# A change to a kernel

A Trainium2 kernel in raw Bass. Each change is traced through the code before it is run; then its result is given, and at the end why.

## The inputs

From the reference program:

~~~python
D_MODEL = 1024
BATCH = 1
SEQ = 1024
DEPTH = 1
DEC_BATCH = 8
DEC_SEQ = 1
PAST_LEN = 1024
PAGE_SIZE = 128
HEAD_DIM = 64
H_A = 8
KV_A = 2
G_A = H_A // KV_A
H_B = 8
WINDOW_A = 128
DILATIONS = ((128, 1), (512, 4), (2048, 16))
WINDOW_B = 2048
BLOCK = 128
BAND = 128
ROT_DIM = HEAD_DIM // 4
ROPE_THETA = 500000.0
Q_A = H_A * HEAD_DIM
K_A = KV_A * HEAD_DIM
Q_B = H_B * HEAD_DIM
D_MIX = Q_A + Q_B
D_IN = Q_A + 2 * K_A + 3 * Q_B
SPLITS = (Q_A, Q_A + K_A, Q_A + 2 * K_A, Q_A + 2 * K_A + Q_B, Q_A + 2 * K_A + 2 * Q_B)
PEER_HEADS = 8
PEER_QDIM = 256
N_KEYS = 128
N_EXPERTS = N_KEYS * N_KEYS
PEER_TOPK = 16
PEER_CHUNK = 128
EPS = 1e-6
kernel_name = 'hymba_swa_sink_dilated_peer_step'
_drawn_inputs = setup_inputs
def setup_inputs(seed: int = 0) -> dict:
    key = jax.random.key(seed)
    ks = jax.random.split(key, 17)
    nrm = lambda k, shape, scale: scale * jax.random.normal(k, shape, jnp.float32)
    w_a_buf = min(WINDOW_A, PAST_LEN)
    w_b_buf = min(WINDOW_B, PAST_LEN)
    return {
        'x_prompt': nrm(ks[0], (BATCH, SEQ, D_MODEL), 1.0),
        'x_sample': nrm(ks[1], (DEC_BATCH, DEC_SEQ, D_MODEL), 1.0),
        'cache_swa_kv': nrm(ks[2], (DEPTH, DEC_BATCH, w_a_buf, 2, KV_A, HEAD_DIM), 1.0),
        'cache_dil_kv': nrm(ks[3], (DEPTH, DEC_BATCH, w_b_buf, 2, H_B, HEAD_DIM), 1.0),
        'attn_norm': 1.0 + nrm(ks[4], (DEPTH, D_MODEL), 0.02),
        'w_in': nrm(ks[5], (DEPTH, D_MODEL, D_IN), D_MODEL ** -0.5),
        'sinks': nrm(ks[6], (DEPTH, H_A), 0.5),
        'out_norm_a': 1.0 + nrm(ks[7], (DEPTH, Q_A), 0.02),
        'out_norm_b': 1.0 + nrm(ks[8], (DEPTH, Q_B), 0.02),
        'w_out': nrm(ks[9], (DEPTH, D_MIX, D_MODEL), D_MIX ** -0.5),
        'ffn_norm': 1.0 + nrm(ks[10], (DEPTH, D_MODEL), 0.02),
        'peer_w_q': nrm(ks[11], (DEPTH, D_MODEL, PEER_HEADS * PEER_QDIM), D_MODEL ** -0.5),
        'peer_sub_keys': nrm(ks[12], (DEPTH, PEER_HEADS, 2, N_KEYS, PEER_QDIM // 2), (PEER_QDIM // 2) ** -0.5),
        'peer_u': nrm(ks[13], (DEPTH, N_EXPERTS, D_MODEL), D_MODEL ** -0.5),
        'peer_v': nrm(ks[14], (DEPTH, N_EXPERTS, D_MODEL), PEER_HEADS ** -0.5),
        'final_norm': 1.0 + nrm(ks[15], (D_MODEL,), 0.02),
    }
def setup_inputs(seed=0):
    import zlib
    import numpy as np
    out = dict(_drawn_inputs(seed))
    spreads = {}
    factors = {'sinks': 6.324,
     'out_norm_a': 10.429,
     'out_norm_b': 10.375,
     'ffn_norm': 10.481,
     'final_norm': 8.112}
    for name, (base, spread) in spreads.items():
        noise = np.random.default_rng([zlib.crc32(name.encode()), seed]).standard_normal(out[name].shape)
        drawn = base * np.exp(spread * noise) if base else spread * noise
        out[name] = jnp.asarray(drawn.astype(out[name].dtype))
    for name, factor in factors.items():
        out[name] = (out[name] * factor).astype(out[name].dtype)
    return out
~~~

## The kernel

This version passes the check below. Parts that the changes do not touch are left out, as marked.

~~~python
import math
from contextlib import ExitStack
import concourse.bass as bass
from concourse import mybir
F32 = mybir.dt.float32
U32 = mybir.dt.uint32
I32 = mybir.dt.int32
ALU = mybir.AluOpType
ACT = mybir.ActivationFunctionType
AX_X = mybir.AxisListType.X
P = 128
D = 1024
NT = 8
NS = 8
# ... lines 15 to 18 left out
KEYS = 128
# ... lines 20 to 29 left out
GROUPS = ((0,), (1, 2), (3, 4), (5, 6), (7, SAMPLE))
ORDER = tuple(t for g in GROUPS for t in g)
OI = {t: i for i, t in enumerate(ORDER)}
RING = 7
ROWS = 3
NEAR = 3
WIDE = 264
# ... lines 37 to 42 left out
EARLY = 1
HELD = [("kva", 0)] + [x for x in PARTS if x[0] not in ("kva", "kb")]
# ... lines 45 to 60 left out
def width_of(group):
    return sum(rows_of(t) for t in group)
def prompt_of(group):
    return tuple(t for t in group if t != SAMPLE)
def projection_stages(g):
    out, later = [], []
    def ripe(now):
        for item in [x for x in later if x[0] <= now]:
            out.append(item[1])
# ... lines 70 to 73 left out
    for c, half in PARTS:
        if c == CHUNKS[0] and half:
            out += [("xm", g, 0), ("xr", g, 0)]
        for t in GROUPS[g]:
            out.append(("z", (c, half), t))
            now += 1
            ripe(now)
            if half:
                later.append((now + 1, ("ze", c, t)))
# ... lines 83 to 121 left out
        after = first[i + 1] if i + 1 < len(first) else [None, None]
# ... lines 123 to 125 left out
def ranking_stages(g):
# ... lines 127 to 146 left out
    for h in range(HEADS):
        one, other = ranks(h), scores(h + 1) if h + 1 < HEADS else []
        while one or other:
            if len(one) >= len(other):
                out.append(one.pop(0))
            else:
                out.append(other.pop(0))
# ... lines 154 to 165 left out
PHASES.append((ranking_stages(LAST) + [(kind, 0, 0) for kind in ("sr0", "sr1", "sr2", "sr3", "sge", "sgd")],))
# ... lines 167 to 185 left out
def times_of(s):
# ... lines 187 to 191 left out
    if kind == "z":
        return (("PE", 1.9 if a[0] == "kva" else 3.6),)
    if kind == "ze":
        return (("ACT", 0.7),) + ((("DVE", 1.7),) if a != "vb" else ())
    if kind == "o":
        return (("PE", 7.2),)
    if kind == "r0":
        return (("DVE", 3.4),)
    return {
        "xq": (("ACT", 1.4),), "xg": (("DVE", 2.7),), "xm": (("PE", 2.6 * len(GROUPS[a] if kind == "xm" else ())),),
        "xr": (("DVE", 3.4),), "zt": (("PE", 0.5 if a == "kva" else 1.8),),
        "zv": (("ACT", 0.35 if a == "kva" else 0.65),),
        "s": (("PE", 0.8 if first else 0.6 + 0.25 * n),), "sm": (("DVE", 1.9 if first else 1.3 + 0.14 * n),),
        "se": (("ACT", 1.4 if first else 1.3 + 0.12 * n),), "p": (("PE", 0.9 if first else 0.8 + 0.4 * n),),
        "pe": (("ACT", 0.5 if first else 0.9 + 0.12 * n),), "v": (("PE", 0.7 if first else 0.7 + 0.3 * n),),
        "vd": (("DVE", 0.6),), "vo": (("ACT", 0.6),),
        "n1": (("ACT", 1.5),), "n2": (("DVE", 2.9),), "n3": (("ACT", 1.3),), "nt": (("PE", 3.3),), "ng": (("ACT", 2.4),),
        "ox": (("DVE", 1.35),), "os": (("ACT", 1.3),), "on": (("DVE", 2.9),), "oh": (("DVE", 1.4),),
        "ht": (("PE", 3.3),), "hv": (("ACT", 1.3),),
        "q": (("PE", 3.0 if len(group) == 1 else 4.0),), "qe": (("ACT", 0.4),), "k": (("PE", 0.45 * max(len(group), 2)),),
        "qt": (("PE", 0.7),), "qc": (("ACT", 0.4),),
        "ke": (("ACT", 0.4),), "r1": (("DVE", 2.4),), "r2": (("DVE", 2.0),), "r3": (("DVE", 2.1),),
        "ge": (("ACT", 0.3),), "gd": (("DVE", 0.9),),
        "sin": (("DVE", 2.2),), "smul": (("DVE", 2.7 if b == 0 else 1.6),), "ssc": (("PE", 1.6),),
        "ssm": (("DVE", 2.6),), "sse": (("ACT", 1.2),), "ssd": (("DVE", 1.5),), "spr": (("PE", 1.5),),
        "spe": (("ACT", 1.0),), "spv": (("PE", 2.4),), "sod": (("DVE", 2.0),), "sfo": (("PE", 1.8),),
# ... lines 218 to 220 left out
def merged(queues):
    queues = [list(q) for q in queues]
    spread = (1.0, SPREAD)
    def work(q):
        return sum(time for s in q for _, time in times_of(s))
    total = [work(q) for q in queues]
    out = []
    while any(queues):
        i = max((i for i, q in enumerate(queues) if q), key=lambda i: -(1.0 - work(queues[i]) / total[i]) * spread[i])
        out.append(queues[i].pop(0))
# ... lines 231 to 234 left out
def filled(first, second):
# ... lines 236 to 238 left out
        at = places_in(line)
        inputs.update({n: inputs_of(n, line, at) for n in range(len(line))})
    ends, free, next_ = ({}, {}), {}, [0, 0]
    def begin(i):
        n = next_[i]
        ready = max([ends[i][m] + HOP for m in known[i][n]], default=0.0)
        return max(ready, free.get(times_of(lines[i][n])[0][0], 0.0))
    while next_[0] < len(first) or next_[1] < len(second):
# ... lines 247 to 255 left out
        for on, time in times_of(lines[i][n]):
            now = free[on] = max(now, free.get(on, 0.0)) + time
        ends[i][n] = now
        next_[i] += 1
        out.append(lines[i][n])
# ... lines 261 to 263 left out
def inputs_of(n, stages, places):
# ... lines 265 to 268 left out
    def last(*kinds):
        return [m for m in range(n) if stages[m][0] in kinds][-1:]
    def items(k, back):
        before = [m for m in range(n) if stages[m][0] == k]
# ... lines 273 to 275 left out
    if kind == "z":
        return at("xg", b, 0) + last("ze") + ([] if early else last("sm") + last("ox"))
    if kind == "ze":
        return at("z", (a, 1), b) + last("zt") + at("xr", GROUP_OF[b], 0)
    if kind == "zt":
        if early:
            return at("ze", a, b) + last("zv")
        return at("ze", a, b) + items("zv", 2) + last("pe") + last("hv") + last("ng")
    if kind == "zv":
        return at("zt", a, b)
    if kind == "s":
        return (last("zv") + last("ze") if b == 0 else []) + items("sm", two) + items("vo", two) + last("ox")
    if kind == "sm":
        return at("s", a, b) + items("p", two) + (last("z") + last("nt") + last("ht") if b == 0 else [])
    if kind == "se":
        return at("sm", a, b)
    if kind == "p":
        return at("se", a, b) + items("pe", two) + (items("vo", 2) if a == 0 else []) + (last("zv") + last("hv") + last("ng") if b == 0 else [])
    if kind == "pe":
        return at("p", a, b) + items("v", two) + (last("z") if b == 0 else [])
# ... lines 296 to 301 left out
    if kind == "q":
        return last("hv") + last("ke") + last("vo")
    if kind == "qe":
        return at("q", a, b) + last("k")
    if kind == "qt":
        return at("qe", a, b)
    if kind == "qc":
        return at("qt", a, b) + last("k")
# ... lines 310 to 315 left out
    if kind == "ge":
        return last("r1")
    if kind == "gd":
        return at("ge", a, b)
    return {
        "xq": last("nt") + (last("v") if a % 2 else []), "xg": at("xq", a, 0),
        "xm": last("xq") + (last("vo") if a != EARLY else []), "xr": last("xm"),
        "n1": last("vo") + last("so") + last("p"), "n2": last("n1"), "n3": last("n2"), "nt": last("n3") + last("pe"),
        "ng": last("nt"), "o": last("ng") + last("ox") + last("sm"), "ox": last("o"), "os": last("ox") + last("nt"),
        "on": last("os"), "oh": last("on"), "ht": last("oh") + last("ng") + last("hv"), "hv": last("ht"),
        "sin": last("v") + last("oh") + last("n3"), "ssc": last("smul") + last("sm"), "ssm": last("ssc"), "sse": last("ssm"),
        "ssd": last("sse"), "spr": last("ssd") + last("ng"), "spe": last("spr"), "spv": last("spe"), "sod": last("spv"),
        "sfo": last("sod"), "so": last("sfo"), "sr0": last("ke"), "sge": last("sr1"), "sgd": last("sge"),
    }.get(kind, [])
def weights_of(n):
# ... lines 331 to 340 left out
    for chunk in chunks:
        if chunk in W_AT and W_AT[chunk][1]:
            b, i = W_AT[chunk]
            out.append(AT[user_of(W_LOADS[b][i - 1])])
    return out
def user_of(chunk):
    kind, g, part = chunk
    if kind == "in":
        return "z", part, GROUPS[max(g, EARLY)][-1]
    if kind == "out":
        return "o", GROUPS[g][-1], part[0]
    return "k", g, 2 * part + 1
BASE = [s for phase in PHASES for s in (filled(*phase) if phase[-1] == projection_stages(EARLY) else merged(phase))]
AT = places_in(BASE)
ENGINES = ("PE", "ACT", "DVE")
LINES = {"PE": ("weigh",), "ACT": ("gate", "diag", "seed", "final"), "DVE": ("weigh", "final", "dot")}
URGENT = {"gate": 0.4, "seed": 0.55, "diag": 0.5, "weigh": 0.6, "final": 0.7, "dot": 1.0}
PACE = 2.75
PE_BIAS = -1.0
# ... lines 360 to 365 stand in the diff
S_SETS = 4
class Planner:
    def __init__(self):
        self.on_pe = {}
        self.order = {e: [] for e in ENGINES}
        self.free = dict.fromkeys(ENGINES, 0.0)
        self.parts = {e: [(n, i, time) for n, s in enumerate(BASE) for i, (on, time) in enumerate(times_of(s)) if on == e]
                      for e in ENGINES}
        self.inputs = [inputs_of(n, BASE, AT) for n in range(len(BASE))]
        self.weights = [weights_of(n) for n in range(len(BASE))]
        self.frees = [m for x in self.weights for m in x]
        self.base = dict.fromkeys(ENGINES, 0)
        self.part_end, self.begins = {}, {}
        self.given = {}
        for n, s in enumerate(BASE):
            if s[0] == "r3":
                self.given.update({(t, s[2]): n for t in s[6]})
            if s[0] == "gd":
                self.given.update({("g", t, s[2]): n for t in GROUPS[s[1]]})
            if s[0] == "sgd":
                self.given[SAMPLE, 0] = n
        self.picks = {(e, k): self.pick_line(e, k) for e in ENGINES for k in LINES[e]}
        self.pick = dict.fromkeys(self.picks, 0)
        self.ends = {}
# ... lines 390 to 395 stand in the diff
        if s[0] == "ze" and s[1] in ("kb", "vb"):
            return 1.4 if s[1] == "vb" else 0.7
        if s[0] == "ht":
            return 1.4
        if s[0] in ("n1", "oh") and s[1] == 0:
            return 11.0
        if s[0] in ("smul", "spv"):
            return 0.9
        return 0.0
    def deadlines(self):
        self.by = []
        cost = [sum(time for on, time in times_of(s) if on != "ACT") for s in BASE]
        marks = [(self.given[0, 0], 0)]
        for t in ORDER[1:]:
            p = [p for p in range(PLACES) if pick_u(p) is not None and tile_of(pick_u(p)) == t][0]
            for h in range(HEADS if t != SAMPLE else 1):
                n = self.given[t, h]
                if n > marks[-1][0]:
                    marks.append((n, max(p + TOPK * h - 10, 1)))
        total = [sum(cost[:n + 1]) for n, _ in marks]
        i = 0
        self.by = [0.0] * (marks[0][0] + 1)
        while i + 1 < len(marks):
            j = max(range(i + 1, len(marks)), key=lambda j: (total[j] - total[i]) / (marks[j][1] - marks[i][1]))
            done = 0.0
            for n in range(marks[i][0] + 1, marks[j][0] + 1):
                done += cost[n]
                self.by.append(marks[i][1] + (marks[j][1] - marks[i][1]) * done / (total[j] - total[i]))
            i = j
        self.by += [PLACES] * (len(BASE) - len(self.by))
        for n, p in marks[1:]:
            reach = {n: 0.0}
            for m in range(n, -1, -1):
                if m in reach:
                    own = sum(time + HOP for _, time in times_of(BASE[m]))
# ... lines 431 to 434 left out
    def pick_line(self, e, k):
        places = [p for p in range(PLACES) if pick_u(p) is not None]
        finals = [final_at(p) for p in places if final_at(p) is not None]
        if k == "dot":
            return [("dot", p, 1.31) for p in places]
        if k == "weigh":
            return [("weigh", p, 1.85 if e == "PE" else 1.36) for p in places]
# ... lines 442 to 449 left out
    def ready_stage(self, e):
        if self.base[e] == len(self.parts[e]):
            return None
        n, i, _ = self.parts[e][self.base[e]]
# ... lines 454 to 473 left out
        if BASE[n][0] == "r3":
            for t in BASE[n][6]:
                if OI[t] >= SLOTS and ("fsum", ORDER[OI[t] - SLOTS]) not in self.ends:
# ... lines 477 to 481 left out
        if BASE[n][0] == "ox":
# ... lines 483 to 485 left out
            elif t >= ROWS:
                if ("frows", t - ROWS) not in self.ends:
                    return None
                ready = max(ready, self.ends["frows", t - ROWS] + 2 * FETCH)
        return ready
    def ready_pick(self, e, line):
        while self.pick[e, line] < len(self.picks[e, line]):
            kind, p, _ = self.picks[e, line][self.pick[e, line]]
            if kind == "dot":
                return self.landed.get(p)
            if kind == "gate":
                if ("dot", p) not in self.ends:
# ... lines 498 to 501 left out
                if self.on_pe[p] and u[0] == "f":
                    return max(self.ends["seed", p], self.ends["dot", p]) if ("seed", p) in self.ends else None
                return None if at is None else max(at, self.ends["dot", p])
            if kind == "seed":
                if p not in self.on_pe:
                    return None
                if not self.on_pe[p]:
                    self.pick[e, line] += 1
                    continue
# ... lines 511 to 514 left out
                if older and len([q for q in self.on_pe if self.on_pe[q] and q < p]) >= DIAGS:
                    if ("weigh", older[0]) not in self.ends:
                        return None
                    at = None if at is None else max(at, self.ends["weigh", older[0]])
                return at
            if kind == "fsum":
                mine = [q for q in range(PLACES) if pick_u(q) is not None and tile_of(pick_u(q)) == p]
                if any(("weigh", q) not in self.ends for q in mine):
                    return None
                return max(self.ends["weigh", q] for q in mine)
            if kind == "fsq":
                return self.ends.get(("fsum", p))
            if kind == "fscale":
                return self.ends.get(("fsq", p))
            if kind == "frows":
                return self.ends.get(("fscale", p))
            gate = self.ends.get(("gate", p))
            if gate is None:
                return None
            if self.on_pe[p] != (e == "PE" or kind == "diag"):
                self.pick[e, line] += 1
                continue
            if kind == "diag":
                return gate
            if e == "PE":
                t = tile_of(pick_u(p))
                if OI[t] and ("fsum", ORDER[OI[t] - 1]) not in self.ends:
                    return None
                free = self.ends["fsum", ORDER[OI[t] - 1]] if OI[t] else 0.0
                return max(free, self.ends["diag", p]) if ("diag", p) in self.ends else None
            return gate
        return None
    def share(self, p, at):
# ... lines 548 to 550 left out
        waits = {"PE": 0.5, "DVE": 0.0}
        for q in range(max(p - RING, 0), p):
            if q in self.on_pe and ("weigh", q) not in self.ends:
                waits["PE" if self.on_pe[q] else "DVE"] += 1.85 if self.on_pe[q] else 1.36
        for q in range(p, min(p + RING, PLACES)):
            if pick_u(q) is not None and ("dot", q) not in self.ends and self.landed.get(q, at + 1.0) <= at:
                waits["DVE"] += 1.31
        for e in waits:
            waits[e] += max(self.free[e], at)
# ... lines 560 to 562 left out
        self.on_pe[p] = waits["PE"] + PE_BIAS <= waits["DVE"]
    def send(self):
# ... lines 565 to 574 left out
        ready = max(ready, self.part_end[key] + (HOP if u[0] == "f" else 12.0))
        if self.sent < RING:
            if self.sent < len(HELD):
                last = AT["z", HELD[self.sent], GROUPS[EARLY][-1]]
                if (last, 0) not in self.part_end:
                    return False
                ready = max(ready, self.part_end[last, 0] + HOP)
        else:
            done = self.ends.get(("weigh", self.gathers[self.sent - RING]))
            if done is None:
                return False
            ready = max(ready, done + HOP)
        self.pool = ready + POOL
        if p % 40 == 20 and p < 80:
            self.others.append((ready, 11.0))
        for job in sorted(j for j in self.others if j[0] <= ready):
            self.dma = max(self.dma, job[0]) + job[1]
            self.others.remove(job)
        self.dma = max(self.dma, ready + 1.3) + (DMA8 if u[0] == "f" else DMA8 + 1.33)
# ... lines 594 to 599 stand in the diff
                pass
            best = None
            for e in ENGINES:
                stage = self.ready_stage(e)
                now = self.free[e]
                first = None
                if stage is not None:
                    n = self.parts[e][self.base[e]][0]
                    first = (max(now, stage), 0 if self.by[n] <= self.place() else 2, "stage")
                for line in LINES[e]:
                    pick = self.ready_pick(e, line)
                    if pick is not None:
                        other = (max(now, pick), URGENT[line], line)
                        first = other if first is None else min(first, other)
                if first is not None and (best is None or first[:2] < best[0][:2]):
                    best = (first, e)
# ... lines 616 to 621 stand in the diff
                self.begins.setdefault(n, at)
                self.part_end[n, i] = self.free[e] = at + time
                if i + 1 == len(times_of(BASE[n])):
                    us = self.transfers_of(n) + 2.6 * self.frees.count(n)
                    if us:
                        self.others.append((at + time + 0.5, us))
                self.order[e].append(("stage", n))
            else:
                kind, p, time = self.picks[e, what][self.pick[e, what]]
                if kind == "dot":
                    self.share(p, at + time + GATE_PE)
                if kind == "gate" and self.on_pe[p] and pick_u(p)[0] == "f":
                    time = GATE_PE
                self.pick[e, what] += 1
# ... lines 636 to 641 stand in the diff
        n = self.pick["DVE", "dot"]
        return self.picks["DVE", "dot"][n][1] if n < len(self.picks["DVE", "dot"]) else PLACES
    def engine_order(self, e):
        out, n = [], 0
        for kind, x in self.order[e]:
            if kind == "stage":
                out += [("stage", BASE[m]) for m in range(n, x + 1)]
                n = x + 1
            else:
                out.append((kind, x))
        return out + [("stage", s) for s in BASE[n:]]
    def in_time(self):
        at = [(self.part_end[n, len(times_of(s)) - 1], 0, n, ("stage", s)) for n, s in enumerate(BASE)]
        latest = 0.0
        for p in range(PLACES):
            latest = max(latest, self.ends.get(("dot", p), latest))
            at.append((latest, 1, p, ("place", p)))
        for t in ORDER:
            at.append((self.ends["frows", t], 2, t, ("final", t)))
            at.append((self.ends["frows", t] + RELOAD, 3, t, ("reload", t)))
# ... lines 662 to 666 left out
Z_ITEMS = [(s[1][0], s[2]) for s in BASE if s[0] == "z" and s[1][1]]
# ... lines 668 to 674 left out
PICKS = [p for p in range(PLACES) if pick_u(p) is not None]
ENTRY = {p: i for i, p in enumerate(PICKS)}
PE_PLACES = [p for p in PICKS if ON_PE[p]]
PE_ORD = {p: i for i, p in enumerate(PE_PLACES)}
# ... lines 679 to 681 left out
def pe_through(t):
    upto = [p for p in PE_PLACES if OI[tile_of(pick_u(p))] <= OI[t]]
    return len(upto), sum(tile_of(pick_u(p)) == t for p in upto)
def build(nc, x_all, xT_all, cache_swa, cache_dil, w_in, sinks, w_out, w_q, keys, peer_uv, ident, gain_cols,
          ffn_gain, final_gain, rope_cs, mask_b, mask_a, mask_sb, mask_sa, iota16, eye8, eye_tok, head_mask, h_rows,
          y_p, y_s, swa_p, dil_p, swa_s, dil_s):
    with ExitStack() as ctx:
        def sb(name, shape, dt=F32):
            return ctx.enter_context(nc.sbuf_tensor(name, shape, dt))
# ... lines 691 to 697 left out
        def scratch(name, shape):
            return nc.dram_tensor(name, shape, F32, kind="Internal").ap()
# ... lines 700 to 713 left out
        S = sb("S", [P, D + 256])
# ... lines 715 to 718 left out
        maskB = sb("maskB", [P, D])
        maskA = sb("maskA", [P, 256])
        hgain = sb("hgain", [P, D])
# ... lines 722 to 724 left out
        qTs = sb("qTs", [P, WIDE])
        qrow = sb("qrow", [P, 2 * KEYS])
# ... lines 727 to 730 left out
        idn = sb("idn", [P, P])
# ... lines 732 to 756 left out
        topif = sb("topif", [P, 2, 2, TOPK])
        cand = sb("cand", [P, 136])
        candv = sb("candv", [P, 2, TOPK])
        candp = sb("candp", [P, 2, TOPK], U32)
        candh = sb("candh", [P, 2, 2, TOPK], U32)
        candf = sb("candf", [P, 2, 2, TOPK])
        onehot = sb("onehot", [P, 2, TOPK, TOPK])
        sel = sb("sel", [P, 2, 2, TOPK])
        gsub = sb("gsub", [P, 3, TOPK])
        gexp = sb("gexp", [P, 3, TOPK])
        gsum = sb("gsum", [P, 3])
        dots = sb("dots", [P, RING])
        cube = sb("cube", [P, RING])
        half = sb("half", [P, RING])
        bent = sb("bent", [P, RING])
        wv = sb("wv", [P, RING])
        sidx = sb("sidx", [64, TOPK], U32)
        sgate = sb("sgate", [64, TOPK])
        idxT = sb("idxT", [P, NS], U32)
        gateT = sb("gateT", [P, NS])
        wz = sb("wz", [P, NS, 8])
        ones = sb("ones", [P, 2])
        s_sink = sb("s_sink", [64, 1])
        s_small = sb("s_small", [64, 9])
        rtmp = onehot[:, 0, :, :].rearrange("p a b -> p (a b)").rearrange("p (i n) -> p i n", i=4)
        rest = wbuf[:, 2:4, :].rearrange("p b n -> p (b n)")
        PTf = PT[:, :, :].rearrange("p b n -> p (b n)")
        qTf = qT[:, :, :, :].rearrange("p s b n -> p (s b n)")
        zbuf = [o_all[:, 512 * i:512 * i + 512] for i in range(2)]
        early_zbuf = [hb[:, 1, 512 * i:512 * i + 512] for i in range(2)]
        xT_flat = {t: T[:, GROUP_OF[t] % 2, GROUPS[GROUP_OF[t]].index(t) * D:(GROUPS[GROUP_OF[t]].index(t) + 1) * D]
                   for t in range(NT)}
        xT_flat[SAMPLE] = xT8[:, :]
        xT = {t: x.rearrange("p (k n) -> p k n", k=KD) for t, x in xT_flat.items()}
        hT = [T[:, g % 2, 0:KD * width_of(group)].rearrange("p (k n) -> p k n", k=KD)
              for g, group in enumerate(GROUPS)]
        def squares_of(t):
            R = rows_of(t)
            if GROUP_OF[t] == EARLY:
                buf = hb[:, 2, :] if t == GROUPS[EARLY][0] else accs[:, 2, :]
                return buf.rearrange("p (k n) -> p k n", k=KD)
            buf = PTf if GROUPS[GROUP_OF[t]].index(t) % 2 and t != SAMPLE else S
            return buf[:, (D if t == SAMPLE else 0):(D if t == SAMPLE else 0) + KD * R].rearrange("p (k n) -> p k n", k=KD)
        def x2_of(t):
# ... lines 801 to 805 left out
        def sums_of(g, j):
            return (pA if g == EARLY else pM)[:, 2 * j:2 * j + 2]
# ... lines 808 to 847 left out
        acc = pb("acc", [P, D])
# ... lines 849 to 851 left out
        pA = pb("pA", [P, 512])
        c_in = sem("c_in")
        c2_in = sem("c2_in")
# ... lines 855 to 901 left out
        q_ev = sem("q_ev")
# ... lines 903 to 905 left out
        k_ev = sem("k_ev")
# ... lines 907 to 943 left out
        Z_UPTO = [sum(len(CHUNKS) * len(GROUPS[i]) for i in range(g + 1)) for g in range(len(GROUPS))]
        ZT_UPTO = [sum(4 * sum(t != SAMPLE for t in GROUPS[i]) for i in range(g + 1))
                   for g in range(len(GROUPS))]
        def stores_of(slot, x):
            return sum(ZBUF[y] % 2 == slot and (y[1] == SAMPLE or y[0] == "kb" or y == ("kva", NT - 1))
# ... lines 949 to 951 left out
        def _(sp):
            def chunk_of(part):
                c, half = part
                w = COLS[c][1]
                c0 = KD * sum(COLS[x][1] for x in CHUNKS[:CHUNKS.index(c)]) + 4 * w * half
# ... lines 957 to 981 left out
            for b in range(4):
                for i in range(len(W_LOADS[b]) - 1):
# ... lines 984 to 987 left out
                    next_load.setdefault(at, []).append((b, i + 1))
# ... lines 989 to 1027 left out
            def wait_zbuf(g):
                last = Z_ITEMS[Z_UPTO[g] - 1]
                for slot in range(2):
                    need(sp, zb_out[slot], 16 * stores_of(slot, last))
# ... lines 1032 to 1104 left out
            for dst, src in ((idn[:, :], ident), (gcol[:, :, :], gain_cols)):
# ... lines 1106 to 1115 left out
            for dst, src in ((maskB[:, :], mask_b), (maskA[:, :], mask_a), (sink[:, :], sinks.broadcast_to([P, HEADS])),
                             (hgain[:, :], ffn_gain.broadcast_to([P, D])), (iota[:, :], iota16),
                             (e8[:, :, :], eye8), (tok8[:, :], eye_tok), (hrow[:, :], h_rows), (fgain[:, :], final_gain.broadcast_to([P, D]))):
                sp.dma_start(dst, src).then_inc(c2_in, 16)
            for r in range(NS):
                sp.dma_start(s_sink[r * 8:r * 8 + 8, :], sinks.rearrange("a h -> h a")).then_inc(c2_in, 16)
# ... lines 1122 to 1124 left out
            for what, s in PLAN_SP:
                if what == "stage":
# ... lines 1127 to 1167 left out
                elif what == "final":
                    store_y(s)
                elif what == "reload":
# ... lines 1171 to 1184 left out
        def _(pool):
            def ring_slot_free(entry):
# ... lines 1187 to 1189 left out
                last = PICKS[entry - RING]
                if ON_PE[last]:
                    pool.wait_ge(v_pe, PE_ORD[last] + 1)
                else:
                    pool.wait_ge(v_dve, DVE_ORD[last] + 1)
# ... lines 1195 to 1210 left out
            for p in PICKS:
                u = pick_u(p)
                if u == ("s", 0):
                    pool.wait_ge(sx_in, 32 * HEADS)
                    pool.wait_ge(h_out, 16)
                    pool.wait_ge(c2_in, 16 * (9 + NS))
# ... lines 1217 to 1222 left out
        def _(pe):
            seen = {"ze": 0, "zv": 0, "ox": 0, "hv": 0, "ng": 0, "ke": 0, "sm": 0, "pe": 0, "vo": 0}
            def z(part, t):
# ... lines 1226 to 1245 left out
                for k in range(4):
                    m = pe.matmul((acc if g == EARLY else pS)[0:R, 512 * (i % 2):512 * (i % 2) + w],
                                  xT[t][:, 4 * half + k, :], weights[:, k * w:(k + 1) * w], start=(half == 0 and k == 0),
                                  stop=(half == 1 and k == 3), skip_group_check=True)
# ... lines 1250 to 1260 left out
            def z_transposes(c, t):
# ... lines 1262 to 1273 left out
                for b in range(1 if c == "kva" else 4):
                    m = pe.transpose(out[:, b * P:(b + 1) * P], src[:, b * P:(b + 1) * P], idn[:, :])
# ... lines 1276 to 1304 left out
            def prob_transposes(t, a):
# ... lines 1306 to 1311 left out
                if t == 0:
                    need(pe, a_o, A - 1)
                    pe.transpose(pT[:, 512 * par:512 * par + P], S[:, 640 * par:640 * par + P], idn[:, :])
                    pe.transpose(pT[:, 512 * par + P:512 * par + 2 * P], S[:, 640 * par + 256:640 * par + 384],
                                 idn[:, :]).then_inc(a_t, 1)
                    return
                need(pe, a_te, A)
                for k in range(blocks_of(t)):
                    pe.transpose(pT[:, k * P:(k + 1) * P], S[:, k * P:(k + 1) * P], idn[:, :])
                for k in range(2):
                    m = pe.transpose(pM[:, 256 + k * P:256 + (k + 1) * P], S[:, D + k * P:D + (k + 1) * P], idn[:, :])
# ... lines 1323 to 1340 left out
            def norm_transposes(t):
# ... lines 1342 to 1344 left out
                for k in range(KD):
                    m = pe.transpose(pT[:, k * P:k * P + R], S[0:R, k * P:(k + 1) * P], idn[0:R, 0:R])
# ... lines 1347 to 1360 left out
            def h_transposes(t):
# ... lines 1362 to 1365 left out
                for k in range(KD):
                    m = pe.transpose(pT[:, k * P:k * P + R], h_of(t)[:, k * P:(k + 1) * P], idn[0:R, 0:R])
                m.then_inc(h_t, 1)
            def queries(g, i):
# ... lines 1370 to 1373 left out
                if i == 0:
                    pe.wait_ge(h_T, sum(len(x) for x in GROUPS[:g + 1]))
                    pe.wait_ge(a_o, HEADS)
                need(pe, k_ev, n)
                for k in range(KD):
                    m = pe.matmul(pA[:, 0:width_of(GROUPS[g])], wbuf[:, b, k * 256 + i % 2 * P:k * 256 + (i % 2 + 1) * P],
                                  hT[g][:, k, :], start=(k == 0), stop=(k == KD - 1))
                m.then_inc(q_mm, 1)
            def first_queries(h):
                b, j = W_AT["q", 0, h]
                pe.wait_ge(wt_in[b], 16 * (j + 1))
                if h == 0:
                    pe.wait_ge(h_T, len(GROUPS[0]))
                    pe.wait_ge(a_o, HEADS)
                need(pe, k_ev, 2 * h)
                for k in range(KD):
                    m = pe.matmul(pA[:, 0:256], hT[0][:, k, :], wbuf[:, b, k * 256:(k + 1) * 256],
                                  start=(k == 0), stop=(k == KD - 1))
                m.then_inc(q_mm, 2)
# ... lines 1393 to 1399 stand in the diff
                pe.wait_ge(q_ev, 2 * h + 2)
                for side in range(2):
                    m = pe.matmul(pA[:, KEYS * side:KEYS * (side + 1)], qTs[:, P * side:P * (side + 1)],
                                  keysT[:, h % 2, side, :], start=True, stop=True)
                m.then_inc(k_mm, 2)
            def key_scores(g, i):
                n = 16 * g + i
                head = i // 2
                if i % 2 == 0:
                    pe.wait_ge(keys_in[head % 2], 16 * (HEADS // 2 * g + head // 2 + 1))
                pe.wait_ge(q_ev, n + 1)
                for t in GROUPS[g]:
                    s, R = PLACE_IN_GROUP[t], rows_of(t)
                    m = pe.matmul(pA[0:R, s * P:(s + 1) * P], qTs[:, columns(t)], keysT[:, head % 2, i % 2, :], start=True, stop=True)
                m.then_inc(k_mm, 1)
            def sample_scores():
                pe.wait_ge(s_mul, NS)
                need(pe, a_max, seen["sm"])
                pe.transpose(pS[0:64, 0:P], s_sc[:, 0, :], idn[:, :])
                pe.transpose(pS[0:64, P:2 * P], s_sc[:, 1, :], idn[:, :])
                pe.transpose(pS[0:64, 256:264], s_scn[0:8, 0, :], idn[0:8, 0:8])
                pe.transpose(pS[0:64, 512:640], s_sc[:, 2, :], idn[:, :])
                pe.transpose(pS[0:64, 640:648], s_scn[0:8, 1, :], idn[0:8, 0:8]).then_inc(s_sT, 1)
            def sample_probs():
                pe.wait_ge(s_prob, 1)
                need(pe, n_T, seen["ng"])
                i64 = idn[0:64, 0:64]
# ... lines 1427 to 1431 left out
            def sample_pv(r):
                c = slice(64 * r, 64 * r + 64)
                last = r == NS - 1
# ... lines 1435 to 1440 left out
                pe.matmul(pS[0:64, 0:512], s_pT[:, 1, c], s_v[r][:, 1, :], start=False, stop=last)
                pe.matmul(pS[0:64, 512:640], s_pT[:, 2, c], s_vA[r], start=False, stop=last).then_inc(s_pv, 1)
            def sample_fold():
                pe.wait_ge(s_dg, 1)
                pe.wait_ge(c2_in, 16 * (9 + NS))
                for half in range(2):
                    m = pe.matmul(pT[0:8, half * 512:(half + 1) * 512], tok8[:, :],
                                  s_od[:, half * 512:(half + 1) * 512], start=True, stop=True)
                m.then_inc(s_fold, 1)
            def weigh(p):
                u, entry = pick_u(p), ENTRY[p]
                t = tile_of(u)
                upto, own = pe_through(t)
                first, last = PE_ORD[p] == upto - own, PE_ORD[p] == upto - 1
                if first:
                    if PE_ORD[p] == 0:
                        pe.wait_ge(z_ev, Z_UPTO[EARLY])
                    need(pe, f_acc, OI[t])
                pe.wait_ge(d_set, PE_ORD[p] + 1)
                if u[0] == "s":
                    w, R = wz[:, u[1], :], NS
                else:
                    w, R = diag[:, PE_ORD[p] % DIAGS, :], P
                for side in range(2):
                    m = pe.matmul(acc[0:R, side * 512:(side + 1) * 512], w,
# ... lines 1466 to 1472 stand in the diff
                kind = s[0]
                if kind == "xm":
                    square_sums(s[1])
                elif kind == "z":
                    z(s[1], s[2])
                elif kind == "zt":
                    z_transposes(s[1], s[2])
                elif kind == "s":
                    scores(s[1], s[2])
                elif kind == "p":
                    prob_transposes(s[1], s[2])
                elif kind == "v":
                    values(s[1], s[2])
                elif kind == "nt":
                    norm_transposes(s[1])
                elif kind == "o":
                    out_projection(s[1], s[2])
                elif kind == "ht":
                    h_transposes(s[1])
# ... lines 1492 to 1512 left out
        def _(act):
            seen = {"z": 0, "nt": 0, "s": 0, "v": 0, "p": 0, "r1": 0}
            def copy(out, in_, scale=1.0):
                return act.activation(out, in_, ACT.Copy, scale=scale)
# ... lines 1517 to 1523 left out
            def z_out(c, t):
                i, R, w = ZI[c, t], rows_of(t), COLS[c][1]
                src = (acc if GROUP_OF[t] == EARLY else pS)[0:R, 512 * (i % 2):512 * (i % 2) + w]
# ... lines 1527 to 1529 left out
                if c == "vb" and t != SAMPLE:
                    copy(VB[:, t, :], src, g).then_inc(z_ev, 1)
# ... lines 1532 to 1535 left out
                need(act, zt_mm, sum(x in ZT for x in older))
                need(act, zb_out[j % 2], 16 * sum(
                    (x[1] == SAMPLE or x[0] == "kb" or x == ("kva", NT - 1)) and ZBUF[x] % 2 == j % 2 for x in older))
                if c == "qa":
                    copy(dst[0:R, :].rearrange("p (b a d) -> p a b d", a=2, b=4),
                         src.rearrange("p (a b d) -> p a b d", a=2, b=4), g).then_inc(z_ev, 1)
                elif c == "kva" and t != SAMPLE:
                    if t >= NEAR:
                        need(act, a_pv, seen["v"])
                    copy(vA[:, t % NEAR, :], src[:, P:256], g)
                    copy(dst[:, 0:P], src[:, 0:P], g).then_inc(z_ev, 1)
                else:
                    copy(dst[0:R, 0:w], src, g).then_inc(z_ev, 1)
            def z_transposed(c, t):
                i = ZT[c, t]
                act.wait_ge(zt_mm, i + 1)
                if c == "kva":
                    if t >= NEAR:
                        need(act, a_s, seen["s"])
                    copy(kTA[:, t % NEAR, :], turned_at(c, t)[:, 0:P]).then_inc(zt_ev, 1)
# ... lines 1556 to 1563 left out
                copy(out, turned_at(c, t).rearrange("p (b n) -> p b n", b=4)).then_inc(zt_ev, 1)
# ... lines 1565 to 1574 left out
            def probs_out(t, a):
# ... lines 1576 to 1579 left out
                if t == 0:
                    need(act, a_pv, A - 1)
                    copy(PT[:, 5 * par:5 * par + 2, :], pT[:, 512 * par:512 * par + 256].rearrange(
# ... lines 1583 to 1585 left out
                for b0, b1 in halves_of(blocks_of(t)):
                    copy(PT[:, b0:b1, :], pT[:, b0 * P:b1 * P].rearrange("p (b n) -> p b n", b=b1 - b0))
                copy(PT[:, 8:10, :], pM[:, 256:512].rearrange("p (b n) -> p b n", b=2)).then_inc(a_te, 1)
            def head_out(t, a):
# ... lines 1590 to 1599 left out
                copy(o_all[:, 512 + p * P + par * HD:512 + p * P + par * HD + HD], src[:, 0:64], arden[:, b, 0:1])
                copy(o_all[:, p * HD + par * 256:p * HD + par * 256 + HD], src[:, 64:128],
# ... lines 1602 to 1612 left out
            def norm_scale(t):
# ... lines 1614 to 1616 left out
                for half in range(2):
                    c = slice(512 * half, 512 * half + 512)
                    m = copy(S[0:R, c], o_all[0:R, c], rsn[0:R, half:half + 1])
                m.then_inc(n_s, 1)
            def norm_gain(t):
                g, R = GROUP_OF[t], rows_of(t)
                act.wait_ge(n_t, OI[t] + 1)
                for k in range(KD):
                    m = copy(hT[g][:, k, columns(t)], pT[:, k * P:k * P + R], gcol[:, 1, k:k + 1])
# ... lines 1626 to 1629 left out
                need(act, n_t, seen["nt"])
                act.activation(S[0:R, 0:D], x2_of(t), ACT.Square, accum_out=ssh[0:R, 0:1]).then_inc(o_sq, 1)
            def h_transposed(t):
                g, R = GROUP_OF[t], rows_of(t)
                act.wait_ge(h_t, OI[t] + 1)
                for half in range(2):
                    m = copy(hT[g][:, 4 * half:4 * half + 4, columns(t)],
                             pT[:, 512 * half:512 * half + 512].rearrange("p (b n) -> p b n", b=4)[:, :, 0:R])
                m.then_inc(h_T, 1)
            def query_out(g, i):
                n = 16 * g + i
                act.wait_ge(q_mm, n + 1)
                need(act, k_mm, n)
                w = width_of(GROUPS[g])
                copy(qTs[:, 0:w], pA[:, 0:w]).then_inc(q_ev, 1)
            def first_rows_out(h):
                act.wait_ge(q_mm, 2 * h + 2)
                need(act, q_t, h)
                copy(qrow[:, :], pA[:, 0:256]).then_inc(q_row, 1)
# ... lines 1649 to 1655 stand in the diff
                slot = 2 * h % SC_SLOTS
                copy(sc[:, slot:slot + 2, 0:P], pA[:, 0:256].rearrange("p (s n) -> p s n", s=2)).then_inc(k_ev, 2)
            def scores_out(g, i):
                n = 16 * g + i
                act.wait_ge(k_mm, n + 1)
                need(act, r_top, n // 2 - 1)
                slot = n % SC_SLOTS
                full = P * len(prompt_of(GROUPS[g]))
                m = copy(sc[:, slot, 0:full], pA[:, 0:full])
                if SAMPLE in GROUPS[g]:
                    m = copy(s_rows[:, KEYS * i:KEYS * (i + 1)], pA[0:NS, full:full + P])
                m.then_inc(k_ev, 1)
            def gate_exp(g, h):
                act.wait_ge(r_sub, seen["r1"])
                n = len(prompt_of(GROUPS[g]))
                act.activation(gexp[:, 0:n, :], gsub[:, 0:n, :], ACT.Exp).then_inc(r_exp, 1)
            def sample_gate_exp():
                act.wait_ge(sr_sub, 1)
                act.activation(gexp[0:64, 1, :], gsub[0:64, 1, :], ACT.Exp).then_inc(sr_exp, 1)
# ... lines 1675 to 1679 left out
            def sample_pT():
                act.wait_ge(s_bT, 1)
                act.wait_ge(s_zero, 1)
                for k in range(3):
                    copy(s_pT[:, k, :].rearrange("p (r x) -> p r x", x=72)[:, :, 0:8],
                         pT[:, 64 * k:64 * k + 64].rearrange("p (r x) -> p r x", x=8))
                copy(s_pTn[0:8, :, :], pT[0:8, 192:320].rearrange("p (s n) -> p s n", s=2)).then_inc(s_bTe, 1)
# ... lines 1687 to 1694 left out
            def seed(p):
# ... lines 1696 to 1699 left out
                copy(diag[:, i % DIAGS, :], idn[:, :], g)
            def pick_gate(p):
# ... lines 1702 to 1707 left out
                if not seeded:
                    copy(half[:, c], x, gate_of(u))
# ... lines 1710 to 1714 left out
            def spread(p):
# ... lines 1716 to 1718 left out
                if u[0] == "s":
                    if u[1] == 0:
                        act.wait_ge(c2_in, 16 * (9 + NS))
                    copy(wz[:, u[1], :], e8[:, u[1], :], w).then_inc(d_set, 1)
                    return
                copy(diag[:, i % DIAGS, :], diag[:, i % DIAGS, :], w).then_inc(d_set, 1)
# ... lines 1725 to 1729 left out
            for what, s in PLAN_OF["ACT"]:
                if what != "stage":
                    {"gate": pick_gate, "seed": seed, "diag": spread, "fsq": final_squares}[what](s)
                    continue
# ... lines 1734 to 1777 left out
        def _(dve):
# ... lines 1779 to 1832 left out
            def maxima(t, a):
                A, par, h = 8 * t + a, a % 2, a // 2 + 4 * (a % 2)
                b = par if t == 0 else 0
                if A == 0:
                    dve.wait_ge(c2_in, 16 * (9 + NS))
# ... lines 1838 to 1843 left out
                if t == 0:
                    need(dve, a_t, A - 1)
                    base = 640 * par
                    dve.tensor_tensor_reduce(S[:, base:base + P], pS[:, 512 * par:512 * par + P], maskB[:, 7 * P:],
# ... lines 1848 to 1850 left out
                else:
                    need(dve, a_t, A)
                    n = blocks_of(t) * P
                    dve.tensor_tensor_reduce(S[:, 0:n], pS[:, 0:n], maskB[:, D - n:], 0.125, NEG, ALU.add, ALU.max,
# ... lines 1855 to 1886 left out
            def h_rows(t):
# ... lines 1888 to 1891 left out
                dve.scalar_tensor_tensor(h_of(t), x2_of(t), rsh[0:R, 0:1], hgain[0:R, :], ALU.mult,
# ... lines 1893 to 2046 left out
            def dot(p):
# ... lines 2048 to 2059 left out
                dve.wait_ge(g_w, e + 1)
                D_()
                dve.scalar_tensor_tensor(accs[:, t % ROWS, :], uv_ring[:, e % RING, D:2 * D], wv[:, e % RING:e % RING + 1],
                                         accs[:, t % ROWS, :], ALU.mult, ALU.add).then_inc(v_dve, 1)
            def final_sum(t):
                i, R = OI[t], rows_of(t)
                upto, own = pe_through(t)
                if t == SAMPLE:
                    dve.wait_ge(x_in[i % ROWS], 16 * (i // ROWS + 1))
                dve.wait_ge(v_pe, upto)
                D_()
                dve.tensor_tensor(accs[0:R, i % ROWS, :], accs[0:R, i % ROWS, :], acc[0:R, :], ALU.add).then_inc(f_acc, 1)
            def final_scale(t):
                i, R = OI[t], rows_of(t)
                dve.wait_ge(f_sq, i + 1)
                rsqrt(rsf[0:R, :], ssf[0:R, :], D, R, 1)
            def final_rows(t):
                i, R = OI[t], rows_of(t)
                D_()
                dve.scalar_tensor_tensor(accs[0:R, i % ROWS, :], accs[0:R, i % ROWS, :], rsf[0:R, 0:1], fgain[0:R, :],
                                         ALU.mult, ALU.mult).then_inc(f_y, 1)
            dve.memset(ss[:, :], 1.0)
            dve.memset(ones[:, :], 1.0).then_inc(x_rs, 1)
            of_picks = {"dot": dot, "weigh": weigh, "fsum": final_sum, "fscale": final_scale, "frows": final_rows}
            for what, s in PLAN_OF["DVE"]:
                if what != "stage":
                    of_picks[what](s)
                    continue
                kind = s[0]
                if kind == "xg":
                    x_gain(s[1])
                elif kind == "xr":
                    x_scale(s[1])
                elif kind == "ze":
                    rope(s[1], s[2])
                elif kind == "sm":
                    maxima(s[1], s[2])
                elif kind == "vd":
                    denominators(s[1], s[2])
                elif kind == "n2":
                    norm(s[1])
                elif kind == "ox":
                    residual(s[1])
                elif kind == "on":
# ... lines 2104 to 2140 left out
def tables(np):
# ... lines 2142 to 2145 left out
    def log_count(dist, branches):
        c = sum(((dist >= 0) & (dist <= w) & (dist % d == 0)).astype(np.int64) for w, d in branches)
# ... lines 2148 to 2157 left out
    mask_sa = np.concatenate([np.zeros((64, P)), new], axis=1)
# ... lines 2159 to 2173 left out
def kernel(x_prompt, x_sample, cache_swa_kv, cache_dil_kv, attn_norm, w_in, sinks, out_norm_a, out_norm_b,
# ... lines 2175 to 2203 left out
    for name in _INS:
        a = np.ascontiguousarray(arrays[name])
        feeds[f"in_{name}"] = a
        args.append(nc.dram_tensor(f"in_{name}", a.shape, mybir.dt.from_np(a.dtype), kind="ExternalInput").ap())
    for name, shape in _OUTS:
        args.append(nc.dram_tensor(f"out_{name}", shape, F32, kind="ExternalOutput").ap())
    build(nc, *args)
    r = run_bass_kernel_spmd(nc, [feeds], core_ids=[0]).results[0]
    got = [np.asarray(r[f"out_{name}"]) for name, _ in _OUTS]
# ... lines 2213 to 2215 left out
~~~

## The check

Each version is built for the chip and then run in the instruction-level simulator with its race detector on. The run must end, and the outputs must be finite and agree with the reference within bounds. A version can fail by a data race, a semaphore race, a deadlock, NaN or inf, wrong values, a read of memory that it has not written, or a refusal by the build. The simulator fills memory that was never written with NaN and refuses most reads of bytes that still belong to an earlier tile.

## Change 1, to the kernel above

~~~diff
--- before.py
+++ after.py
@@ -360,6 +360,7 @@
 RELOAD = 8.0
 GATE_PE, GATE_DVE = 1.15, 1.45
 DIAGS = 6
+SPELL, BUSY, FILL, WARM_ONE = 3.4, 2.2, 0.8, 0.43
 DMA8 = 2.55
 POOL = 1.4
 FETCH = 12.0
@@ -390,6 +391,7 @@
         self.landed, self.sent, self.dma, self.pool = {}, 0, 0.0, 0.0
         self.gathers = [p for p in range(PLACES) if pick_u(p) is not None]
         self.others = []
+        self.spells = []
         self.deadlines()
     def transfers_of(self, n):
         s = BASE[n]
@@ -594,6 +596,13 @@
         self.landed[p] = self.dma + 1.6
         self.sent += 1
         return True
+    def warm_up(self, at):
+        gap = at - self.free["PE"]
+        recent = sum(min(b, at) - max(a, at - SPELL) for a, b in self.spells[-40:] if b > at - SPELL)
+        n = int(min(BUSY - recent, FILL * gap) / WARM_ONE)
+        if ("dot", 0) in self.ends and n > 0:
+            self.order["PE"].append(("warm", n))
+            self.spells.append((self.free["PE"], self.free["PE"] + n * WARM_ONE))
     def plan(self):
         while True:
             while self.send():
@@ -616,6 +625,9 @@
             if best is None:
                 break
             (at, _, what), e = best
+            if e == "PE":
+                self.warm_up(at)
+                begun = at
             if what == "stage":
                 n, i, time = self.parts[e][self.base[e]]
                 self.base[e] += 1
@@ -636,6 +648,8 @@
                 self.ends[kind, p] = at + time + HOP
                 self.free[e] = at + time
                 self.order[e].append((kind, p))
+            if e == "PE":
+                self.spells.append((begun, self.free[e]))
         assert self.sent == len(self.gathers) and all(self.base[e] == len(self.parts[e]) for e in ENGINES)
         return self.on_pe
     def place(self):
@@ -1393,7 +1407,7 @@
             def first_query_transposes(h):
                 pe.wait_ge(q_row, h + 1)
                 for side in range(2):
-                    m = pe.transpose(pA[:, 256 + P * side:256 + P * (side + 1)], qrow[:, P * side:P * (side + 1)], idn[:, :])
+                    m = pe.transpose(pA[:, P * side:P * (side + 1)], qrow[:, P * side:P * (side + 1)], idn[:, :])
                 m.then_inc(q_t, 1)
             def first_key_scores(h):
                 pe.wait_ge(keys_in[h % 2], 16 * (h // 2 + 1))
@@ -1466,7 +1480,14 @@
                                   uv_ring[:, entry % RING, D + side * 512:D + (side + 1) * 512],
                                   start=first, stop=last, skip_group_check=True)
                 m.then_inc(v_pe, 1)
+            def warm(n):
+                pe.wait_ge(c2_in, 16 * (9 + NS))
+                for _ in range(n):
+                    pe.matmul(pA[:, 256:512], idn[:, :], hgain[:, 0:256], start=True, stop=True, skip_group_check=True)
             for what, s in PLAN_OF["PE"]:
+                if what == "warm":
+                    warm(s)
+                    continue
                 if what == "weigh":
                     weigh(s)
                     continue
@@ -1649,7 +1670,7 @@
             def first_queries_out(h):
                 act.wait_ge(q_t, h + 1)
                 need(act, k_mm, 2 * h)
-                copy(qTs[:, 0:256], pA[:, 256:512]).then_inc(q_ev, 2)
+                copy(qTs[:, 0:256], pA[:, 0:256]).then_inc(q_ev, 2)
             def first_scores_out(h):
                 act.wait_ge(k_mm, 2 * h + 2)
                 need(act, r_top, h - 1)
~~~

### Trace

1. The hunks in order.
 - A constant line adds `SPELL, BUSY, FILL, WARM_ONE`.
 - `Planner.__init__` gains `self.spells`.
 - `warm_up(at)` appends `("warm", n)` to `order["PE"]`.
 - `plan` calls it for PE picks and sets `begun`. After the pick, `plan` appends the spell.
 - `first_query_transposes` now writes `pA[:, 0:256]` instead of `pA[:, 256:512]`.
 - PE gets `warm(n)`: a wait on `c2_in` for 272, then n matmuls into `pA[:, 256:512]` from `idn` and `hgain[:, 0:256]`. The PE loop dispatches it.
 - `first_queries_out` reads `pA[:, 0:256]`.

2. Planner arithmetic. `at` is `max(free, ready)`, so `gap >= 0`. With an empty history and a gap of 2 us, `min(2.2, 1.6)/0.43` gives n = 3. With a gap of 0, n = 0 and nothing is appended. With `recent` above 2.2 the value is negative or truncates to 0, and `n > 0` rejects it. n is at most 5. `begun` is set under the same `e == "PE"` test that later reads it, and `e` does not change in between. `self.free["PE"]` is not advanced, so the existing choice of picks is unchanged.

3. Does `engine_order` carry the new kind? For `kind != "stage"` it runs `out.append((kind, x))`, so `("warm", 3)` survives, and only stages move `n`. `in_time` reads `part_end` and `ends`, never `order`. The lines that build `PLAN_OF` are left out. The PE loop tests "warm" before `kind = s[0]`, so an integer is never subscripted.

4. Can a warm block land within an accumulation group of bank pA? `start=True` clears the written bits of the whole 2 KiB bank in all four quadrants, which the Trainium skill's PSUM page states for `first_mm`. `first_queries` runs k = 0..7 inside one call, `queries` likewise, and key scores are single start/stop matmuls. Warm blocks stand only between plan items. The groups that span plan items are z (two halves, in `acc` or `pS`) and weigh (`acc`), which are other banks. Clearing bits leaves data, so results in pA[:, 0:256] that wait to be read stay intact.

5. Group-0 ranking, h = 0. `first_queries(0)` writes pA[:, 0:256] and raises `q_mm` to 2. ACT waits `q_mm >= 2`, copies to `qrow` and raises `q_row` to 1. PE waits `q_row >= 1`, and only then do the transposes overwrite pA[:, 0:256], so the moved write follows the completed read. `q_t` becomes 1, ACT reads pA[:, 0:256] into `qTs`, and `q_ev` becomes 2. `first_key_scores(0)` waits `q_ev >= 2` before overwriting the same columns.

6. The next trips. `first_scores_out(0)` waits `k_mm >= 2`, reads pA[:, 0:256] and raises `k_ev` to 2. `first_queries(1)` needs `k_ev` 2. At h = 4, the queries need `k_ev` 8, the transposes `q_row` 5 and the key scores `q_ev` 10. At h = 7 the values are 14, 8 and 16. `qrow` is rewritten only after `q_t` h, and `qTs` only after `k_mm` 2h. Every reuse of the lower half is therefore ordered; using one region instead of two opens no window.

7. Does anything else live in pA[:, 256:512]? `queries` writes at most 256 columns: pairs are 256 wide, and the last group is 128 + 8 = 136. `key_scores` reaches at most column 2*128 = 256, also for SAMPLE at place 1. `sums_of(EARLY, j)` takes 2j:2j+2, which is 0:4 for two tiles. The readers `query_out`, `scores_out` and `first_scores_out` stay below 256.

8. Attention values are the doubtful case. `first_queries` waits `a_o >= HEADS` before touching pA, which suggests the value outputs sit there. `head_out` reads `src[:, 0:64]` and `src[:, 64:128]`, 128 columns per head; two parities need 256 columns if packed. The lines defining `src` are left out, so their offset cannot be read. If they lay at 256*par, warm would overwrite odd heads.

9. Early z transposes take 512 columns through `turned_at`, whose definition is left out. The early phase runs alongside ranking, which uses pA[:, 0:256] in the passing kernel. A 512-column output in that bank would already collide, so pA is an unlikely home.

10. Warm operands. `idn` is [128,128] fp32 and `hgain[:, 0:256]` is [128,256] fp32, both in SBUF. The output is [128,256] fp32 inside one bank, within the 512-column limit. `hgain` is loaded under `c2_in`: nine tables plus NS sink loads give 17*16 = 272, which is exactly `16 * (9 + NS)`. Those loads sit in SP's preamble before its plan loop, and the first dot is planned well after it. The full-total wait is one that DVE's `maxima` already makes at A = 0. The printed lines show no cycle, and no partial count is used. `idn` was consumed by earlier PE transposes, and `h_rows` only reads `hgain`.

11. Neighbours and completion. Warm matmuls increment nothing, so no counter shifts. Nobody reads their output. Repeated writes to the same columns come from one engine, whose matmuls complete in program order.

12. Same-bank access is the other suspicion. After `first_queries(1)` PE may warm into pA[:, 256:512] while ACT copies pA[:, 0:256]. On silicon the Trainium skill's PSUM page calls a TensorE write beside a ScalarE read of one bank and quadrant a collision, even at disjoint columns. Here no semaphore separates the two. Whether the simulator judges by bank or by bytes decides this. The passing kernel gives a hint: the visible tensors are acc, pS and pT with two banks each, plus pM and pA, which fills all eight. In tile 0 the prob stage needs only `a_o` A - 1 while two heads are in flight, so value writes and head-out reads of opposite parity probably share a bank. `pM` also holds prob transposes at 256:512, and other results such as its sums at 0:4. That points to byte-level judgement without proving it.

13. Weighing. Counts, operands and accumulation groups close on printed lines. The riskiest access is the warm write to pA[:, 256:512] beside ACT's reads of pA[:, 0:256]. It is disjoint in bytes by `pA[:, 0:256]` in both changed lines, but shares the bank. A bank-level report (B) is the main danger, followed by value outputs stored in the upper half. The forecast is a pass, with moderate confidence.

Verdict before the run: it passes the check (chance of passing: 69 in 100).

### Result

The version failed with a data race.

~~~text
PsumBankConflict: PSUM bank conflict (core 0): Activation READ(pA) and the earlier PE WRITE(pA) both use PSUM bank 7, partitions 0-31, and nothing orders them: the earlier instruction is PE instruction #295 and engine Activation is only synchronized with PE instructions through #292.
Prior Instruction I-5199 :  PE Matmult out=[dt.float32@pA_set+256:[[512, 128], [1, 256]]] in=[dt.float32@hgain_set:[[1024, 128], [1, 256]], dt.float32@idn_set:[[128, 128], [1, 128]]] start_tensor_calc=True stop_tensor_calc=True tile_size=(128, 128) tile_position=(0, 0) 
Current Instruction I-11184 : ACT Activation out=[dt.float32@sc_set+512:[[1024, 128], [256, 2], [1, 128]]] in=[dt.float32@pA_set:[[512, 128], [1, 256]], 0, 1, 0] func=ActivationFunctionType.Copy  update:S[k_ev]+=2
~~~

## Trying a fix

Step 12 names this fault. PE #295 is a warm matmul at `pA_set+256`; the `sc_set+512` copy in `first_scores_out`, an odd head, is ordered only through #292, yet shares bank 7. Warming needs a bank without concurrent readers: `acc` inside an open weigh group, adding zeros.

~~~diff
--- before.py
+++ after.py
@@ -1484,11 +1484,14 @@
                 pe.wait_ge(c2_in, 16 * (9 + NS))
                 for _ in range(n):
-                    pe.matmul(pA[:, 256:512], idn[:, :], hgain[:, 0:256], start=True, stop=True, skip_group_check=True)
+                    pe.matmul(acc[0:4, 0:256], e8[:, 0, 4:8], hgain[:, 0:256], start=False, stop=False, skip_group_check=True)
+            opened = False
             for what, s in PLAN_OF["PE"]:
                 if what == "warm":
-                    warm(s)
+                    if opened:
+                        warm(s)
                     continue
                 if what == "weigh":
                     weigh(s)
+                    opened = PE_ORD[s] + 1 < pe_through(tile_of(pick_u(s)))[0]
                     continue
                 kind = s[0]
~~~

While `opened` holds, `acc` has no reader: `final_sum` waits for the group's last `v_pe`, which comes after every warm matmul. `start=False` clears no bits, and `e8[:, 0, 4:8]` is likely zero, as `spread` needs one-hot rows, so sums stay unchanged. Warm blocks outside groups are skipped. The risks are left-out `e8` contents, the four-column output tile inside a wider group, and a second fault in the moved transposes. The fix probably passes. Chance of passing: 83 in 100.

The patched version passed the check.

The run drew no report from the patched `warm`; the printed lines do not show how many warm blocks fall inside an open group, and the patched version was not run on a chip. The patch cures the fault. It gives up blocks outside an open weigh group, which `warm_up` still enters in `spells`, and loads four stationary columns, which give four output partitions, instead of 128. That `e8[:, 0, 4:8]` is zero was a guess at left-out lines; the agreeing outputs support it as far as such blocks ran. The moved transposes passed too.

## Why change 1 failed

PSUM must be guarded by bank and quadrant, not by address, as the Trainium skill's PSUM page says and the report enforces. Before the change, the waits on `q_row`, `q_ev` and `k_ev` put each group-0 ranking write to pA behind ACT's last read; `warm` waits for `c2_in` alone.

A run on a chip could go wrong too: that page reports an error and mostly wrong data for the reader when a TensorE write and a ScalarE read collide.

The trace in hindsight. Step 12 found the fault and then let it go. It noted "Here no semaphore separates the two", yet concluded "That points to byte-level judgement without proving it". The hint rested on a guess that value writes and head-out reads share a bank, whose placement was never established; `need(pe, a_o, A - 1)` alone shows no shared bank. That `pM` holds two kinds of result shows nothing either, unless two engines' accesses to it are found with no wait between them. Setting `k_mm >= 2 * h + 2` beside the waits of `warm`, with the bank rule, would have decided it.

Steps 5 and 6 are right about the moved columns but trace ordering only for the old users of the bank, never for warm against ACT's reads. Step 11's "Nobody reads their output" does not answer a bank rule, under which reads of other columns count too. Step 4's list of groups that span plan items leaves out `sample_pv(r)`, which accumulates over its calls until `last`; it does so in `pS`, so the conclusion for `pA` is untouched. The second fear, value outputs in the upper half, stays unproved; the patched version's `warm` no longer writes pA.

To carry over. When an access to a PSUM tensor is added, list every other engine's access to that bank and quadrant, whatever the columns, and find the wait or chain of waits that orders each one with the added access. If there is none, disjoint columns do not close the suspicion.
